# A change to a kernel

A Trainium2 kernel in Tile for eight cores. Each change is traced through the code before it is run; then its result is given, and at the end why.

## The inputs

From the reference program:

~~~python
D_MODEL = 2048
BATCH = 1
SEQ = 512
DEPTH = 2
GRID_W = 64
Q_BLOCK = 128
NORM_EPS = 1e-6
ROPE_THETA = 10000.0
NEG_INF = -1e30
A_HEADS = 8
A_DQK = 64
A_DV = 2 * A_DQK
A_WIDTH = A_HEADS * A_DV
B_HEADS = 8
B_NOPE = 128
B_ROPE = 64
B_DV = 128
B_Q_RANK = 768
B_KV_RANK = 512
B_WIDTH = B_HEADS * B_DV
C_HEADS = 8
C_DH = 128
C_WIDTH = C_HEADS * C_DH
NA_KH = 8
NA_KW = 16
D_HEADS = 8
D_KV_HEADS = 2
D_DH = 128
D_WIDTH = D_HEADS * D_DH
EVEN_SPLITS = (A_HEADS * 2 * A_DQK, A_HEADS * 2 * A_DQK, A_WIDTH, A_WIDTH,
               B_Q_RANK, B_KV_RANK, B_ROPE, B_WIDTH)
ODD_SPLITS = (C_WIDTH, C_WIDTH, C_WIDTH, C_WIDTH,
              D_HEADS * D_DH, D_KV_HEADS * D_DH, D_KV_HEADS * D_DH, D_WIDTH)
EVEN_IN = sum(EVEN_SPLITS)
ODD_IN = sum(ODD_SPLITS)
N_EVEN = (DEPTH + 1) // 2
N_ODD = DEPTH // 2
kernel_name = "hybrid_diffattn_mla_natten_axialgqa_encoder"
_drawn_inputs = setup_float32
def setup_float32(seed: int = 0) -> dict:
    key = jax.random.key(0)
    ks = jax.random.split(key, 20)
    def nrm(k, shape, scale):
        return jax.random.normal(k, shape, jnp.float32) * scale
    def gain(k, shape):
        return 1.0 + 0.02 * jax.random.normal(k, shape, jnp.float32)
    return {
        "x": nrm(ks[0], (BATCH, SEQ, D_MODEL), 1.0),
        "pre_norm": gain(ks[1], (DEPTH, D_MODEL)),
        "post_norm": gain(ks[2], (DEPTH, D_MODEL)),
        "even_w_in": nrm(ks[3], (N_EVEN, D_MODEL, EVEN_IN), D_MODEL ** -0.5),
        "even_w_out": nrm(ks[4], (N_EVEN, A_WIDTH + B_WIDTH, D_MODEL), (A_WIDTH + B_WIDTH) ** -0.5),
        "diff_lambda_q1": nrm(ks[5], (N_EVEN, A_DQK), 0.1),
        "diff_lambda_k1": nrm(ks[6], (N_EVEN, A_DQK), 0.1),
        "diff_lambda_q2": nrm(ks[7], (N_EVEN, A_DQK), 0.1),
        "diff_lambda_k2": nrm(ks[8], (N_EVEN, A_DQK), 0.1),
        "diff_subln": gain(ks[9], (N_EVEN, A_DV)),
        "mla_q_norm": gain(ks[10], (N_EVEN, B_Q_RANK)),
        "mla_w_uq": nrm(ks[11], (N_EVEN, B_Q_RANK, B_HEADS * (B_NOPE + B_ROPE)), B_Q_RANK ** -0.5),
        "mla_kv_norm": gain(ks[12], (N_EVEN, B_KV_RANK)),
        "mla_w_ukv": nrm(ks[13], (N_EVEN, B_KV_RANK, B_HEADS * (B_NOPE + B_DV)), B_KV_RANK ** -0.5),
        "odd_w_in": nrm(ks[14], (N_ODD, D_MODEL, ODD_IN), D_MODEL ** -0.5),
        "odd_w_out": nrm(ks[15], (N_ODD, C_WIDTH + D_WIDTH, D_MODEL), (C_WIDTH + D_WIDTH) ** -0.5),
        "na_rpb": nrm(ks[16], (N_ODD, C_HEADS, 2 * NA_KH - 1, 2 * NA_KW - 1), 0.1),
        "gqa_q_norm": gain(ks[17], (N_ODD, D_DH)),
        "gqa_k_norm": gain(ks[18], (N_ODD, D_DH)),
    }
def setup_float32(seed=0):
    import zlib
    import numpy as np
    out = dict(_drawn_inputs(seed))
    spreads = {}
    factors = {'diff_lambda_q1': 64.0,
     'mla_q_norm': 8.0,
     'mla_kv_norm': 8.0,
     'gqa_q_norm': 8.0,
     'gqa_k_norm': 8.0,
     'diff_lambda_k2': 3.291,
     'diff_subln': 5.172,
     'na_rpb': 6.976}
    for name, (base, spread) in spreads.items():
        noise = np.random.default_rng([zlib.crc32(name.encode()), seed]).standard_normal(out[name].shape)
        drawn = base * np.exp(spread * noise) if base else spread * noise
        out[name] = __import__('jax').numpy.asarray(drawn.astype(out[name].dtype))
    for name, factor in factors.items():
        out[name] = (out[name] * factor).astype(out[name].dtype)
    return out
def setup_inputs():
    return {k: jnp.asarray(v).astype(jnp.bfloat16) for k, v in setup_float32(0).items()}
~~~

## The kernel

This version passes the check below. Parts that the changes do not touch are left out, as marked.

~~~python
import math
import numpy as np
from concourse import mybir, bass
F32 = mybir.dt.float32
F16 = mybir.dt.float16
BF = mybir.dt.bfloat16
ACTF = mybir.ActivationFunctionType
OP = mybir.AluOpType
AX = mybir.AxisListType
GROUPS = [list(range(8))]
NBANK = {"a": 4, "s": 2, "w": 1, "o": 1}
def input_shard_spec():
    c = ("core_a", "core_b", "hbm")
    return {
        "mla_w_uq": (None, None, c),
        "mla_w_ukv": (None, None, c),
        "na_rpb": (None, c, None, None),
    }
def _consts():
    p = np.arange(128)
    ident = np.eye(128, dtype=np.float32)
    selh = (p[:, None] % 64 == p[None, :] % 64).astype(np.float32)
    sel8 = np.zeros((128, 8), np.float32)
    for r in range(64):
        sel8[r, r % 8] = 1.0
    kc = np.arange(64)[None, :]
    cc = (p % 64)[:, None]
    c0 = np.clip(cc - 8, 0, 48)
    mask = np.where((kc >= c0) & (kc < c0 + 16), 3e38, -1e30).astype(np.float32)
    flip = np.zeros((128, 64), np.float32)
    flip[np.arange(64), 63 - np.arange(64)] = 1.0
    f32 = np.concatenate([ident, selh, sel8, mask, flip], 1)
    t = np.arange(512, dtype=np.float64)
    inv = 10000.0 ** (-np.arange(32, dtype=np.float64) / 32)
    ang = t[None, :] * inv[:, None]
    cos, sin = np.cos(ang), np.sin(ang)
    tq = np.concatenate([cos, cos, -sin, sin], 0) * 192.0 ** -0.5
    cosd = np.concatenate([cos] * 4, 0)
    sind = np.concatenate([sin] * 4, 0)
    al = -np.abs(p[:, None] + 384 - np.arange(896)[None, :]).astype(np.float64)
    dupi = np.zeros((128, 128))
    dupr = np.zeros((128, 128))
    for m in range(128):
        i = m % 64
        dupi[i, m] = 1.0
        if i < 32:
            dupr[i + 32, m] = -1.0
        else:
            dupr[i - 32, m] = 1.0
    row, col = t // 64, t % 64
    ar, ac = row[:, None] * inv[None, :], col[:, None] * inv[None, :]
    dcos = np.concatenate([np.cos(ar), np.cos(ar), np.cos(ac), np.cos(ac)], 1)
    dsin = np.concatenate([-np.sin(ar), np.sin(ar), -np.sin(ac), np.sin(ac)], 1)
    dcos = dcos.reshape(4, 128, 128).transpose(1, 0, 2).reshape(128, 512)
    dsin = dsin.reshape(4, 128, 128).transpose(1, 0, 2).reshape(128, 512)
    f16 = np.concatenate([al, dupi, dupr, tq, cosd, sind, dcos, dsin], 1).astype(np.float16)
    return np.ascontiguousarray(f32), np.ascontiguousarray(f16)
def kernel(tc, ins, outs):
    nc = tc.nc
    V, S, P, T = nc.vector, nc.scalar, nc.gpsimd, nc.tensor
    ds = bass.ds
    pid = nc.partition_id()
    cf32, cf16 = _consts()
    cf32_d = nc.inline_tensor(cf32, name="cf32")
    cf16_d = nc.inline_tensor(cf16, name="cf16")
    slopes_d = nc.inline_tensor(
        np.repeat((2.0 ** (-np.arange(1, 9))).astype(np.float32)[:, None], 128, 1), name="slopes"
    )
    dq = cf16[:, 1152 + 1536:].reshape(128, 2, 4, 128)
    dq_d = nc.inline_tensor(np.ascontiguousarray(dq.transpose(2, 0, 1, 3)), name="dquart")
    NOSYNC = mybir.DependencyInfo(mybir.DependencyClass.NoSync, mybir.DependencyReason.DATA)
    SYNC = mybir.DependencyInfo(mybir.DependencyClass.Sync, mybir.DependencyReason.DATA)
    x = ins["x"]
    W0, W1 = ins["even_w_in"], ins["odd_w_in"]
    out = outs[0]
    EPS = 1e-6
    from contextlib import ExitStack
    es = ExitStack()
    with es:
        cp = es.enter_context(tc.sbuf_pool(name="cp", bufs=1))
        wp = es.enter_context(tc.sbuf_pool(name="wp", bufs=1))
        tp = es.enter_context(tc.sbuf_pool(name="tp", bufs=2))
        ps = es.enter_context(tc.psum_pool(name="ps", bufs=8))
        def bank(dt=F32, tag="w"):
            return ps.tile([128, 512 if dt == F32 else 1024], dt, name="bank" + tag, tag=tag, bufs=NBANK[tag])
        def after(ins_, other):
            tc.add_manual_dep(ins_.ins, other.ins.name, SYNC, reason="load pacing")
        xo = cp.tile([128, 1024], BF, name="xo", tag="xo")
        gpre1 = cp.tile([128, 1024], BF, name="gpre1", tag="gpre1")
        c32 = cp.tile([128, 392], F32, name="c32")
        for h in range(2):
            nc.sync.dma_start(out=xo[h * 64:(h + 1) * 64, :], in_=x[0, ds(pid * 64, 64), h * 1024:(h + 1) * 1024])
        S.dma_start(out=c32[:], in_=cf32_d[:, :])
        for h in range(2):
            S.dma_start(out=gpre1[h * 64:(h + 1) * 64, :],
                        in_=ins["pre_norm"][0:1, h * 1024:(h + 1) * 1024].broadcast_to([64, 1024]))
        def wcol(W, off, n):
            return W[0, :, ds(off, n)].rearrange("(k p) c -> p k c", p=128)
        pad = cp.tile([16, 127], BF, name="pad")
        V.memset(pad[:], 0.0)
        tt = cp.tile([64, 17, 64], BF, name="tt")
        P.memset(tt[:], 0.0)
        wcv = wp.tile([128, 16, 168], BF, name="wcv")
        wva = wp.tile([128, 16, 128], BF, name="wva")
        wqk = wp.tile([128, 16, 256], BF, name="wqk", tag="wqk")
        wg = wp.tile([128, 16, 256], BF, name="wg", tag="wg")
        nc.sync.dma_start(out=wcv[:, :, 0:96], in_=wcol(W0, pid * 96 + 4096, 96))
        nc.sync.dma_start(out=wcv[:, :, 96:160], in_=wcol(W0, pid * 64 + 4864, 64))
        nc.sync.dma_start(out=wcv[:, :, 160:168], in_=wcol(W0, pid * 8 + 5376, 8))
        paced = []
        def load(t_, src):
            paced.append(nc.sync.dma_start(out=t_, in_=src))
            return paced[-1]
        smalls = []
        def small_load(t_, src):
            smalls.append(nc.sync.dma_start(out=t_, in_=src))
        ld_k = load(wqk[:, :, 128:256], wcol(W0, pid * 128 + 1024, 128))
        nc.sync.dma_start(out=pad[0:15, 48:79], in_=ins["na_rpb"][0, 0, :, :])
        gcv = cp.tile([128, 160], BF, name="gcv")
        nc.sync.dma_start(out=gcv[:, 0:96], in_=ins["mla_q_norm"][0:1, ds(pid * 96, 96)].broadcast_to([128, 96]))
        nc.sync.dma_start(out=gcv[:, 96:160], in_=ins["mla_kv_norm"][0:1, ds(pid * 64, 64)].broadcast_to([128, 64]))
        slope = cp.tile([128, 1], F32, name="slope")
        nc.sync.dma_start(out=slope[:], in_=slopes_d[ds(pid, 1), :].rearrange("o p -> p o"))
        lam4 = cp.tile([128, 4, 64], BF, name="lam4")
        for i, nme in enumerate(("diff_lambda_q1", "diff_lambda_k1", "diff_lambda_q2", "diff_lambda_k2")):
            nc.sync.dma_start(out=lam4[:, i, :], in_=ins[nme][0:1, :].broadcast_to([128, 64]))
        subln = cp.tile([128, 128], BF, name="subln")
        nc.sync.dma_start(out=subln[:], in_=ins["diff_subln"][0:1, :].broadcast_to([128, 128]))
        c16 = cp.tile([128, cf16.shape[1]], F16, name="c16")
        nc.sync.dma_start(out=c16[:, 0:896], in_=cf16_d[:, 0:896])
        ld_q = load(wqk[:, :, 0:128], wcol(W0, pid * 128, 128))
        ld_v = load(wva[:], wcol(W0, pid * 128 + 2048, 128))
        ld_ga = load(wg[:, :, 0:128], wcol(W0, pid * 128 + 3072, 128))
        pad_d = nc.dram_tensor("rpb_pad", [16, 127], BF)
        ld_pad = nc.sync.dma_start(out=pad_d[:, :], in_=pad[:])
        ld_c = load(c16[:, 896:2688], cf16_d[:, 896:2688])
        wukv = wp.tile([128, 4, 256], BF, name="wukv")
        load(wukv[:], ins["mla_w_ukv"][0, :, :].rearrange("(p k) c -> p k c", k=4))
        wuq = wp.tile([128, 6, 256], BF, name="wuq")
# ... lines 140 to 144 left out
        small_load(tt[:, 1:16, :], bass.AP(a0.tensor, a0.offset, [[1, 64], [127, 15], [1, 64]]))
        ld_gb = load(wg[:, :, 128:256], wcol(W0, pid * 128 + 5440, 128))
        def wout(name, W, tag):
            w_ = wp.tile([128, 16, 256], BF, name=name, tag=tag)
            v_ = W[0, :, ds(pid * 256, 256)].rearrange("(k p) c -> p k c", p=128)
            for h in range(2):
                load(w_[:, h * 8:(h + 1) * 8, :], v_[:, h * 8:(h + 1) * 8, :])
            return w_
        wo1 = wout("wo1", ins["even_w_out"], "wo1")
        xr = cp.tile([128, 4, 256], BF, name="xr")
        small_load(xr[:], x[0, :, ds(pid * 256, 256)].rearrange("(t p) c -> p t c", p=128))
        gpost1 = cp.tile([128, 256], BF, name="gpost1")
        small_load(gpost1[:], ins["post_norm"][0:1, ds(pid * 256, 256)].broadcast_to([128, 256]))
        gpost2 = cp.tile([128, 256], BF, name="gpost2")
        small_load(gpost2[:], ins["post_norm"][1:2, ds(pid * 256, 256)].broadcast_to([128, 256]))
        g2row = cp.tile([2, 128], BF, name="g2row")
        small_load(g2row[:], ins["pre_norm"][1, ds(pid * 256, 256)].rearrange("(k p) -> k p", p=128))
        grp, qtr = pid // 4, pid % 4
        gkn = cp.tile([128, 2, 128], BF, name="gkn")
        small_load(gkn[:, 0, :], ins["gqa_q_norm"][0:1, :].broadcast_to([128, 128]))
        small_load(gkn[:, 1, :], ins["gqa_k_norm"][0:1, :].broadcast_to([128, 128]))
        dqt = cp.tile([128, 2, 128], F16, name="dqt")
        small_load(c16[:, 2688:3712], cf16_d[:, 2688:3712])
        small_load(dqt[:], dq_d[ds(qtr, 1), :, :, :].rearrange("o p a b -> p (o a) b"))
        w2v = wp.tile([128, 16, 256], BF, name="w2v")
        w2k = wp.tile([128, 16, 256], BF, name="w2k")
        w2c = wp.tile([128, 16, 256], BF, name="w2c")
        w2g = wp.tile([128, 16, 256], BF, name="w2g", tag="wg")
        load(w2v[:, :, 0:128], wcol(W1, pid * 128 + 2048, 128))
        load(w2v[:, :, 128:256], wcol(W1, pid * 128 + 4096, 128))
        load(w2k[:, :, 0:128], wcol(W1, grp * 128 + 5120, 128))
        n_mid = len(paced)
        load(w2k[:, :, 128:256], wcol(W1, grp * 128 + 5376, 128))
        n_early = len(paced)
# ... lines 179 to 182 left out
        wo2 = wout("wo2", ins["odd_w_out"], "wqk")
# ... lines 184 to 186 left out
        warm = cp.tile([1, 2], F32, name="warm")
# ... lines 188 to 193 left out
        def seg(n):
            a = o_[0]
            o_[0] += n
            return c16[:, a:a + n]
        alb, dupi, dupr, tq, cosd, sind, dcos, dsin = [seg(n) for n in (896, 128, 128, 512, 512, 512, 512, 512)]
        identh = cp.tile([128, 128], F16, name="identh")
        V.tensor_copy(identh[:], identf)
        mhalf = cp.tile([128, 8], F32, name="mhalf")
        P.memset(mhalf[:], -0.5)
        def powh(out_, in_, cols):
            P.tensor_tensor(out=out_, in0=in_, in1=mhalf[:, 0:cols], op=OP.pow)
        def rstd(out_, sum_, n, cols, eps=EPS):
            ms = tp.tile([128, 8], F32, name="ms", tag="ms")
            i_ = V.tensor_scalar(ms[:, 0:cols], sum_, 1.0 / n, eps, OP.mult, OP.add)
            powh(out_, ms[:, 0:cols], cols)
            return i_
        def gather(dst, src, pat, sem, **kw):
            return sem[0].remote_dma_broadcast_einops(dst, src, remote_sem=sem[1], repeat=pat, **kw)
        def gather1(pairs):
            with tc.collective(replica_groups=GROUPS, shared_outs=[p_[0] for p_ in pairs], sems=1) as cc:
                inc = 0
                for d_, s_, pat, kw in pairs:
                    inc += cc.remote_dma_broadcast_einops(d_, s_, remote_sem=cc.sems[0], repeat=pat, **kw)
                cc.wait_inc(cc.sems[0], inc, acquire=[p_[0] for p_ in pairs])
        def gather2(a, b):
            with tc.collective(replica_groups=GROUPS, shared_outs=[a[0][:], b[0][:]], sems=2) as cc:
                incs = [cc.remote_dma_broadcast_einops(d_[:], s_[:], remote_sem=cc.sems[n], repeat="R p t -> S p R t")
                        for n, (d_, s_) in enumerate((a, b))]
                for n, (d_, s_) in enumerate((a, b)):
                    cc.wait_inc(cc.sems[n], incs[n], acquire=[d_[:]])
        ssx = cp.tile([128, 2], F32, name="ssx")
        junk = tp.tile([128, 512], F16, name="junk", tag="junk")
        S.activation(junk[:], xo[:, 0:512], ACTF.Square, accum_out=ssx[:, 0:1])
        junkv = tp.tile([128, 512], F16, name="junkv", tag="junkv", bufs=1)
        V.tensor_tensor_reduce(out=junkv[:], in0=xo[:, 512:1024], in1=xo[:, 512:1024], scale=1.0, scalar=0.0,
                               op0=OP.mult, op1=OP.add, accum_out=ssx[:, 1:2])
# ... lines 230 to 232 left out
        r0 = cp.tile([128, 1], F32, name="r0")
        rstd(r0[:], pr_[:, 0:1], 2048, 1)
        h16 = cp.tile([128, 1024], F16, name="h16", tag="h16")
        hs = cp.tile([128, 4, 64, 4], F16, name="hs", tag="hs")
        HT = wp.tile([128, 4, 8, 64, 4], F16, name="HT", tag="HT")
# ... lines 238 to 245 left out
        with tc.collective(replica_groups=GROUPS, shared_outs=[HT[:]], sems=4) as cc:
# ... lines 247 to 250 left out
            for i in range(4):
                cc.wait_inc(cc.sems[i], incs[i], acquire=[HT[:, i, :, :, :]])
        def wkt(i, c):
            return (c % 2) * 8 + 2 * i + c // 2
# ... lines 255 to 269 left out
        lj = tp.tile([128, 64], F32, name="lj")
        lsum = cp.tile([128, 2], F32, name="lsum")
# ... lines 272 to 274 left out
        lexp = cp.tile([128, 2], F32, name="lexp")
        S.activation(lexp[:], lsum[:], ACTF.Exp)
        lam_init = 0.8 - 0.6 * math.exp(0.0)
        nlam = cp.tile([128, 1], F32, name="nlam")
        V.tensor_sub(nlam[:], lexp[:, 1:2], lexp[:, 0:1])
        V.tensor_scalar_add(nlam[:], nlam[:], -lam_init)
        irho = cp.tile([128, 1], F32, name="irho")
        V.tensor_scalar(irho[:], nlam[:], -1.0, None, OP.mult)
        V.tensor_tensor(out=irho[:], in0=irho[:], in1=nlam[:], op=OP.max)
        V.tensor_scalar_max(irho[:], irho[:], 1.0)
        V.reciprocal(irho[:], irho[:])
        lrs = cp.tile([128, 2], F32, name="lrs")
        V.tensor_copy(lrs[:, 0:1], irho[:])
        V.tensor_tensor(out=lrs[:, 1:2], in0=nlam[:], in1=irho[:], op=OP.mult)
        epsr = cp.tile([128, 1], F32, name="epsr")
        V.tensor_scalar(epsr[:], irho[:], irho[:], EPS, OP.mult, OP.mult)
        alt = cp.tile([128, 896], F16, name="alt")
        V.tensor_scalar(alt[:], alb, slope[:, 0:1], None, OP.mult)
        sublg = cp.tile([128, 128], F32, name="sublg")
        V.tensor_scalar_mul(sublg[:], subln[:], 0.5 * (1.0 - lam_init))
        const_es.close()
        def proj_T(w, n0, at={}):
            pp = bank(tag="a")
            for n in range(16):
                if n in at:
                    at[n]()
                i, c = n // 4, n % 4
                T.matmul(pp[:], w[:, wkt(i, c), n0:n0 + 128], HT[:, i, :, :, c], start=(n == 0), stop=(n == 15))
            return pp
        def proj_tok(w, n0, ts=range(4), pp=None):
            pp = pp or bank(tag="a")
            for t in ts:
                for i in range(4):
                    for c in range(4):
                        T.matmul(pp[:, t * 128:(t + 1) * 128], HT[:, i, 2 * t:2 * t + 2, :, c], w[:, wkt(i, c), n0:n0 + 128],
                                 start=(i + c == 0), stop=(i + c == 6))
            return pp
        def gate(pg, name, u=None):
            th = tp.tile([128, 512], F16, name="th" + name, tag="th")
            S.activation(th[:], pg[:], ACTF.Tanh, scale=0.5)
            if u is None:
                u = cp.tile([128, 512], F16, name="u" + name)
            V.scalar_tensor_tensor(out=u[:], in0=th[:], scalar=1.0, in1=pg[:], op0=OP.add, op1=OP.mult)
            return u
        ORDERED = {mybir.EngineType.PE, mybir.EngineType.Activation, mybir.EngineType.DVE}
        region = ExitStack()
        region.enter_context(tc.manual_schedule(engines=ORDERED))
        ssum = cp.tile([128, 8], F32, name="ssum")
        def latv(t, a, b):
            return latp[t // 2][:, (t % 2) * 168 + a:(t % 2) * 168 + b]
        for t in range(4):
            junk = tp.tile([128, 512], F16, name="junk", tag="junk")
            S.activation(junk[:, 0:96], latv(t, 0, 96), ACTF.Square, accum_out=ssum[:, t:t + 1])
            last_ss = S.activation(junk[:, 96:160], latv(t, 96, 160), ACTF.Square, accum_out=ssum[:, 4 + t:5 + t])
        cx = cp.tile([128, 4, 168], F16, name="cx")
        for t in range(4):
            S.activation(cx[:, t, 160:168], latv(t, 160, 168), ACTF.Copy)
        kT = cp.tile([128, 512], F16, name="kT")
        S.activation(kT[:], proj_T(wqk, 128)[:], ACTF.Copy)
        qT = cp.tile([128, 512], F16, name="qT")
        S.activation(qT[:], proj_T(wqk, 0)[:], ACTF.Copy, scale=0.125)
        sg1 = cp.tile([128, 8, 8], F32, name="sg1")
        gather1([(sg1[:], ssum[:], "R p c -> S p R c", {})])
        tot = cp.tile([128, 8], F32, name="tot")
# ... lines 339 to 341 left out
        rq = cp.tile([128, 8], F32, name="rq")
# ... lines 343 to 353 left out
        cqs = cp.tile([96, 512], F16, name="cqs")
        cks = cp.tile([72, 512], F16, name="cks")
# ... lines 356 to 360 left out
        cq = cp.tile([128, 6, 512], F16, name="cq", tag="cq")
        ckv = cp.tile([128, 4, 512], F16, name="ckv", tag="ckv")
        krg = cp.tile([64, 512], F16, name="krg")
# ... lines 364 to 366 left out
        vA = cp.tile([128, 4, 128], F16, name="vA")
        V.tensor_copy(vA[:].rearrange("p t c -> p (t c)"), proj_tok(wva, 0)[:])
        uAg = cp.tile([128, 4, 128], F16, name="uAg")
        ga = [None]
        def gate_a(n):
            ga[0] = proj_tok(wg, 0, (2 * n, 2 * n + 1), ga[0])
        def gate_a_out():
            uA = gate(ga[0], "A")
            V.tensor_tensor(out=uAg[:], in0=uA[:].rearrange("p (t c) -> p t c", t=4),
                            in1=sublg[:].unsqueeze(1).to_broadcast([128, 4, 128]), op=OP.mult)
        ogA = cp.tile([128, 512], F16, name="ogA")
        sA = [dict() for _ in range(4)]
        def a_scores(t):
            tsl = slice(t * 128, (t + 1) * 128)
            mx = tp.tile([128, 2], F32, name="mx", tag="mx", bufs=5)
            sm = tp.tile([128, 2], F32, name="sm", tag="sm", bufs=5)
            pr = []
            for m in range(2):
                pS = bank(tag="s")
                T.matmul(pS[:], qT[m * 64:(m + 1) * 64, tsl], kT[m * 64:(m + 1) * 64, :], start=True, stop=True)
                sb = tp.tile([128, 512], F32, name="sS", tag="sS%d" % m)
                V.tensor_tensor_reduce(out=sb[:], in0=pS[:], in1=alt[:, 384 - 128 * t:896 - 128 * t], scale=-1.0,
                                       scalar=3e38, op0=OP.add, op1=OP.min, accum_out=mx[:, m:m + 1])
                p_ = tp.tile([128, 512], F16, name="pA", tag="pA%d" % m, bufs=3)
# ... lines 391 to 393 left out
        def a_diag(t):
            rs = tp.tile([128, 2], F32, name="rs", tag="rs", bufs=3)
            V.reciprocal(rs[:], sA[t]["sm"][:])
            dg = tp.tile([128, 2, 128], F16, name="dgA", tag="dgA")
            for m in range(2):
                V.tensor_scalar(dg[:, m, :], identh[:], rs[:, m:m + 1], lrs[:, m:m + 1], OP.mult, OP.mult)
            sA[t].update(dg=dg)
        def a_weights(t):
            pr, dg = sA[t]["pr"], sA[t]["dg"]
            pW = bank()
            for kt in range(4):
                for m in range(2):
                    T.matmul(pW[:, kt * 128:(kt + 1) * 128], pr[m][:, kt * 128:(kt + 1) * 128], dg[:, m, :],
                             start=(m == 0), stop=(m == 1))
            wT = tp.tile([128, 512], F16, name="wT", tag="wT")
            S.activation(wT[:], pW[:], ACTF.Copy)
            sA[t].update(wT=wT)
        def a_values(t):
            wT = sA[t]["wT"]
            po = bank(tag="o")
            for kt in range(4):
                T.matmul(po[:, 0:128], wT[:, kt * 128:(kt + 1) * 128], vA[:, kt, :], start=(kt == 0), stop=(kt == 3))
            so = tp.tile([128, 1], F32, name="so", tag="so", bufs=4)
            osb = tp.tile([128, 128], F32, name="osb", tag="osb", bufs=4)
            junk = tp.tile([128, 512], F16, name="junk", tag="junk")
            S.activation(junk[:, 0:128], po[:, 0:128], ACTF.Square, accum_out=so[:])
            S.activation(osb[:], po[:, 0:128], ACTF.Copy)
            sA[t].update(so=so, osb=osb)
        def a_norm(t):
            ro = tp.tile([128, 1], F32, name="ro", tag="ro", bufs=4)
            rstd(ro[:], sA[t]["so"][:], 128, 1, eps=epsr[:, 0:1])
            sA[t].update(ro=ro)
        def a_gate(t):
            og = tp.tile([128, 128], F16, name="og", tag="og", bufs=3)
            V.scalar_tensor_tensor(out=og[:], in0=sA[t]["osb"][:], scalar=sA[t]["ro"][:], in1=uAg[:, t, :], op0=OP.mult, op1=OP.mult)
            sA[t].update(og=og)
        def a_out(t):
            pt = bank(F16)
            T.transpose(pt[:, 0:128], sA[t]["og"][:], identh[:])
            S.activation(ogA[:, t * 128:(t + 1) * 128], pt[:, 0:128], ACTF.Copy)
        OTA = wp.tile([128, 8, 512], F16, name="OTA", tag="OTA")
        last_og = [None]
        def attn_T(name, smm, v, uT, bias=None):
            og_ = cp.tile([128, 512], F16, name="og" + name)
            d_ = [dict() for _ in range(4)]
            po_ = [None]
            def scores(t):
                pS = bank(tag="s")
                smm(t, pS)
                d_[t].update(pS=pS)
            def probs(t):
                pS = d_[t]["pS"]
                mx = tp.tile([128, 2], F32, name="mx" + name, tag="mx", bufs=5)
                sm = tp.tile([128, 2], F32, name="sm" + name, tag="sm", bufs=5)
                p_ = tp.tile([128, 512], F16, name="p" + name, tag="pA%d" % (t % 2), bufs=3)
                if bias is not None:
                    sb = tp.tile([128, 512], F32, name="sS" + name, tag="sS%d" % (t % 2))
                    V.tensor_tensor_reduce(out=sb[:], in0=pS[:], in1=bias(t), scale=-1.0, scalar=3e38, op0=OP.add,
                                           op1=OP.min, accum_out=mx[:, 0:1])
                    S.activation(p_[:], sb[:], ACTF.Exp, bias=mx[:, 0:1], scale=-1.0, accum_out=sm[:, 0:1])
                else:
                    V.reduce_max(mx[:, 0:1], pS[:], AX.X, negate=True)
                    S.activation(p_[:], pS[:], ACTF.Exp, bias=mx[:, 0:1], accum_out=sm[:, 0:1])
                d_[t].update(p=p_, sm=sm)
            def diag(t):
                sm = d_[t]["sm"]
                V.reciprocal(sm[:, 1:2], sm[:, 0:1])
                dg = tp.tile([128, 128], F16, name="dg" + name, tag="dg" + name)
                V.tensor_scalar(dg[:], identh[:], sm[:, 1:2], 0.5, OP.mult, OP.mult)
                d_[t].update(dg=dg)
            def weights(t):
                p_, dg = d_[t]["p"], d_[t]["dg"]
                pT = bank()
                for kt in range(4):
                    T.matmul(pT[:, kt * 128:(kt + 1) * 128], p_[:, kt * 128:(kt + 1) * 128], dg[:], start=True, stop=True)
                wT = tp.tile([128, 512], F16, name="wT" + name, tag="wT")
                S.activation(wT[:], pT[:], ACTF.Copy)
                d_[t].update(wT=wT)
            def values(t):
                wT = d_[t]["wT"]
                if t % 2 == 0:
                    po_[0] = bank(tag="o")
                o0 = (t % 2) * 128
                for kt in range(4):
                    T.matmul(po_[0][:, o0:o0 + 128], v(kt), wT[:, kt * 128:(kt + 1) * 128], start=(kt == 0), stop=(kt == 3))
                if t % 2 == 1:
                    h2 = slice((t // 2) * 256, (t // 2) * 256 + 256)
                    last_og[0] = V.tensor_tensor(out=og_[:, h2], in0=po_[0][:, 0:256], in1=uT[:, h2], op=OP.mult)
            return og_, ((0, 0, scores), (1, 0, probs), (2, 0, diag), (2, 1, weights), (3, 1, values))
        def pipeline(tasks, fill, post):
            last = max(n + t_[0][-1][0] for n, t_ in enumerate(tasks) if t_)
            for step in range(last + 1):
                for late in (0, 1):
                    for k in range(8):
                        for n, t_ in enumerate(tasks):
                            if t_ and k < len(t_[0]) and t_[0][k][1] == late and n + t_[0][k][0] == step:
                                t_[0][k][2](t_[1])
                    if late == 0:
                        for f in fill.get(step, ()):
                            f()
                for f in post.get(step, ()):
                    f()
        a_stages = ((0, 0, a_scores), (2, 0, a_diag), (2, 1, a_weights), (3, 1, a_values), (4, 1, a_norm), (5, 1, a_gate),
                    (6, 1, a_out))
        kn = cp.tile([128, 512], F16, name="kn")
        vB = cp.tile([128, 4, 128], F16, name="vB")
        kr1 = cp.tile([128, 512], F32, name="kr1", tag="xo")
        kr2 = cp.tile([128, 512], F32, name="kr2", tag="gpre1")
        kpe = cp.tile([128, 512], F16, name="kpe")
        qn = cp.tile([128, 512], F16, name="qn")
        qp = cp.tile([128, 512], F16, name="qp")
        uB = cp.tile([128, 512], F16, name="uB")
        mb = {}
        def mla_kv():
            pkn = mb["kn"] = bank(tag="a")
            for k in range(4):
                T.matmul(pkn[:], wukv[:, k, 0:128], ckv[:, k, :], start=(k == 0), stop=(k == 3))
            pv = mb["v"] = bank(tag="a")
            for t in range(4):
                for k in range(4):
                    T.matmul(pv[:, t * 128:(t + 1) * 128], ckv[:, k, t * 128:(t + 1) * 128], wukv[:, k, 128:256],
                             start=(k == 0), stop=(k == 3))
        def mla_kv_out():
            V.tensor_copy(kn[:], mb["kn"][:])
            S.activation(vB[:].rearrange("p t c -> p (t c)"), mb["v"][:], ACTF.Copy)
        def mla_rope_k():
            for nme, w_ in (("r1", dupi), ("r2", dupr)):
                mb[nme] = bank(tag="a")
                T.matmul(mb[nme][:], w_[0:64, :], krg[:], start=True, stop=True)
        def mla_rope_out():
            V.tensor_tensor(out=kr1[:], in0=mb["r1"][:], in1=cosd, op=OP.mult)
            V.tensor_tensor(out=kr2[:], in0=mb["r2"][:], in1=sind, op=OP.mult)
            P.tensor_tensor(out=kpe[:], in0=kr1[:], in1=kr2[:], op=OP.add)
        def mla_q(n):
            pq_ = mb["q%d" % n] = bank(tag="a")
            for k in range(6):
                T.matmul(pq_[:], wuq[:, k, n * 128:(n + 1) * 128], cq[:, k, :], start=(k == 0), stop=(k == 5))
        def mla_qn_out():
            S.activation(qn[:], mb["q0"][:], ACTF.Copy, scale=192.0 ** -0.5)
        def mla_qp_out():
            V.tensor_tensor(out=qp[:], in0=mb["q1"][:], in1=tq, op=OP.mult)
        gb = [None]
        def gate_b(n):
            if n == 0:
                gb[0] = bank(tag="a")
            for k in range(8 * n, 8 * n + 8):
                i, c = k // 4, k % 4
                T.matmul(gb[0][:], wg[:, wkt(i, c), 128:256], HT[:, i, :, :, c], start=(k == 0), stop=(k == 15))
        def smm_b(t, pS):
            T.matmul(pS[:], qn[:, t * 128:(t + 1) * 128], kn[:], start=True, stop=False)
            T.matmul(pS[:], qp[:, t * 128:(t + 1) * 128], kpe[:], start=False, stop=True)
        def out_half(pm, O_, wo, w0, ts, first):
            for t in ts:
                if len(pm) <= t:
                    pm.append(bank(tag="a"))
                for r in range(8):
                    m_ = T.matmul(pm[t][:, 0:256], O_[:, r, t * 128:(t + 1) * 128], wo[:, w0 + r, :],
                                  start=(first and r == 0), stop=(not first and r == 7))
            return m_
        ogB, b_stages = attn_T("B", smm_b, lambda kt: vB[:, kt, :], uB)
        pm = []
        OTB = wp.tile([128, 8, 512], F16, name="OTB", tag="OTB")
        L = lambda f, *a: (lambda: f(*a))
        pipeline([(a_stages, t) for t in range(4)] + [None] + [(b_stages, t) for t in range(4)],
                 {0: [L(gate_a, 0)], 1: [L(gate_a, 1)], 2: [mla_kv], 3: [mla_rope_k, L(mla_q, 0)], 4: [L(mla_q, 1)],
                  5: [L(gate_b, 0)], 6: [L(gate_b, 1)]},
                 {1: [gate_a_out], 2: [mla_kv_out], 3: [mla_rope_out, mla_qn_out], 4: [mla_qp_out],
                  6: [lambda: gate(gb[0], "B", uB)]})
        gather2((OTA, ogA), (OTB, ogB))
        ah = out_half(pm, OTA, wo1, 0, range(4), True)
        region.close()
        after(paced[n_mid], last_og[0])
        st1 = cp.tile([128, 16], F32, name="st1")
        for t in range(4):
            junkv = tp.tile([128, 512], F16, name="junkv", tag="junkv", bufs=1)
            xx = V.tensor_tensor_reduce(out=junkv[:, 0:256], in0=xr[:, t, :], in1=xr[:, t, :], scale=1.0, scalar=0.0,
                                        op0=OP.mult, op1=OP.add, accum_out=st1[:, 12 + t:13 + t])
            tc.add_manual_dep(xx.ins, last_og[0].ins.name, NOSYNC, reason="behind the attention")
        g2p = cp.tile([128, 2], F32, name="g2p")
        identb = cp.tile([2, 2], BF, name="identb")
        V.tensor_copy(identb[:], c32[0:2, 0:2])
        gp = bank(BF)
        gt_ = T.transpose(gp[:, 0:2], g2row[:, :], identb[:])
        tc.add_manual_dep(gt_.ins, ah.ins.name, NOSYNC, reason="behind the attention")
        V.tensor_copy(g2p[:], gp[:, 0:2])
        bh = out_half(pm, OTB, wo1, 8, range(4), False)
        mg = cp.tile([128, 4, 256], F32, name="mg", tag="mg")
        def sq(src, acc):
            junk = tp.tile([128, 512], F16, name="junk", tag="junk")
            S.activation(junk[:, 0:256], src, ACTF.Square, accum_out=acc)
        for t in range(4):
            V.tensor_tensor(out=mg[:, t, :], in0=pm[t][:, 0:256], in1=gpost1[:], op=OP.mult)
            sq(pm[t][:, 0:256], st1[:, t:t + 1])
            sq(mg[:, t, :], st1[:, 4 + t:5 + t])
            junkv = tp.tile([128, 256], F32, name="junkf", tag="junkf")
            V.tensor_tensor_reduce(out=junkv[:, 0:256], in0=mg[:, t, :], in1=xr[:, t, :], scale=1.0, scalar=0.0,
                                   op0=OP.mult, op1=OP.add, accum_out=st1[:, 8 + t:9 + t])
        flipb = cp.tile([64, 64], BF, name="flipb")
        V.tensor_copy(flipb[:], c32[0:64, 328:392])
        ttm = cp.tile([128, 16, 64], BF, name="ttm")
        for h in range(2):
            pt_ = bank()
            for par in range(2):
                fl = T.matmul(pt_[par * 64:(par + 1) * 64, :], flipb[:],
                              tt[:, 1 - par + 8 * h:9 - par + 8 * h, :], start=True, stop=True)
                tc.add_manual_dep(fl.ins, bh.ins.name, NOSYNC, reason="while the statistics are exchanged")
            V.tensor_tensor(out=ttm[:, 8 * h:8 * h + 8, :], in0=pt_[:].rearrange("p (a b) -> p a b", a=8),
                            in1=maskc.unsqueeze(1).to_broadcast([128, 8, 64]), op=OP.min)
        sg2 = cp.tile([128, 8, 16], F32, name="sg2")
        gather1([(sg2[:], st1[:], "R p c -> S p R c", {})])
        tt2 = cp.tile([128, 16], F32, name="tt2")
        V.tensor_reduce(out=tt2[:], in_=sg2[:].rearrange("p r c -> p c r"), axis=AX.X, op=OP.add)
        rm = cp.tile([128, 4], F32, name="rm")
        rstd(rm[:], tt2[:, 0:4], 2048, 4)
        q1 = cp.tile([128, 4], F32, name="q1")
        V.tensor_tensor(out=q1[:], in0=tt2[:, 4:8], in1=rm[:], op=OP.mult)
        V.scalar_tensor_tensor(out=q1[:], in0=tt2[:, 8:12], scalar=2.0, in1=q1[:], op0=OP.mult, op1=OP.add)
        V.tensor_tensor(out=q1[:], in0=q1[:], in1=rm[:], op=OP.mult)
        V.tensor_tensor(out=q1[:], in0=q1[:], in1=tt2[:, 12:16], op=OP.add)
        r2 = cp.tile([128, 4], F32, name="r2")
        ms2_ = rstd(r2[:], q1[:], 2048, 4)
        x1 = cp.tile([128, 4, 256], F32, name="x1")
        h2_ = cp.tile([128, 4, 256], F16, name="h2_", tag="h16")
        hs2 = cp.tile([128, 4, 2, 128], F16, name="hs2", tag="hs")
        HT2 = wp.tile([128, 4, 8, 2, 128], F16, name="HT2", tag="HT")
        for t in range(4):
            xi = V.scalar_tensor_tensor(out=x1[:, t, :], in0=mg[:, t, :], scalar=rm[:, t:t + 1], in1=xr[:, t, :], op0=OP.mult, op1=OP.add)
            tc.add_manual_dep(xi.ins, ms2_.ins.name, NOSYNC, reason="the norm chain first")
        for t in range(4):
            S.activation(h2_[:, t, :], x1[:, t, :], ACTF.Copy, scale=r2[:, t:t + 1])
            hp = bank(F16, tag="swso"[t])
            for k in range(2):
                T.transpose(hp[:, k * 128:(k + 1) * 128], h2_[:, t, k * 128:(k + 1) * 128], identh[:])
            V.tensor_tensor(out=hs2[:, t, :, :], in0=hp[:, 0:256].rearrange("p (k t) -> p k t", k=2),
                            in1=g2p[:].unsqueeze(2).to_broadcast([128, 2, 128]), op=OP.mult)
        with tc.collective(replica_groups=GROUPS, shared_outs=[HT2[:]], sems=4) as cc:
            incs = []
            for t in range(4):
                incs.append(cc.remote_dma_broadcast_einops(
                    HT2[:, t, :, :, :], hs2[:, t, :, :], remote_sem=cc.sems[t], repeat="R p k t -> S p R k t"))
            for t in range(4):
                cc.wait_inc(cc.sems[t], incs[t], acquire=[HT2[:, t, :, :, :]])
        KS = [(k // 2, k % 2, k) for k in range(16)]
        pvq = [bank(tag="a") for _ in range(2)]
        first2 = None
        def vq_tile(t):
            for r, kk, k in KS:
                mm_ = T.matmul(pvq[t // 2][:, (t % 2) * 256:(t % 2) * 256 + 256], HT2[:, t, r, kk, :], w2v[:, k, :],
                               start=(k == 0), stop=(k == 15))
            return mm_
        region = ExitStack()
        region.enter_context(tc.manual_schedule(engines=ORDERED))
# ... lines 646 to 648 left out
        hq = cp.tile([128, 16, 128], F16, name="hq", tag="cq")
        V.tensor_copy(hq[:], HT2[:, ds(qtr, 1), :, :, :].rearrange("p o r k t -> p (o r k) t"))
        pkv = bank(tag="a")
        for r, kk, k in KS:
            T.matmul(pkv[:, 0:256], hq[:, k, :], w2k[:, k, :], start=(k == 0), stop=(k == 15))
        vq_tile(3)
        def swap32(ap):
            return ap.rearrange("p (g b c) -> p g b c", b=2, c=32)
        def rope_tok(dst, src, cosT, sinT, n, name):
            rt = tp.tile([128, 512], F16, name="rt" + name, tag="rt", bufs=1)
            sv, sn, rv = swap32(src), swap32(sinT), swap32(rt[:, 0:n])
            V.tensor_tensor(out=rv[:, :, 0, :], in0=sv[:, :, 1, :], in1=sn[:, :, 0, :], op=OP.mult)
            V.tensor_tensor(out=rv[:, :, 1, :], in0=sv[:, :, 0, :], in1=sn[:, :, 1, :], op=OP.mult)
            r3 = tp.tile([128, 512], F16, name="r3" + name, tag="r3", bufs=1)
            V.tensor_tensor(out=r3[:, 0:n], in0=src, in1=cosT, op=OP.mult)
            V.tensor_tensor(out=dst, in0=r3[:, 0:n], in1=rt[:, 0:n], op=OP.add)
        kvs = cp.tile([128, 256], F16, name="kvs")
        ssk = tp.tile([128, 1], F32, name="ssk")
        junk = tp.tile([128, 512], F16, name="junk", tag="junk")
        S.activation(junk[:, 0:128], pkv[:, 0:128], ACTF.Square, accum_out=ssk[:])
        rk = cp.tile([128, 1], F32, name="rk")
        rstd(rk[:], ssk[:], 128, 1)
        kg = tp.tile([128, 512], F16, name="kg", tag="kg", bufs=1)
        V.scalar_tensor_tensor(out=kg[:, 0:128], in0=pkv[:, 0:128], scalar=rk[:], in1=gkn[:, 1, :], op0=OP.mult, op1=OP.mult)
        kro = tp.tile([128, 512], F16, name="kro", tag="kro")
        rope_tok(kro[:, 0:128], kg[:, 0:128], dqt[:, 0, :], dqt[:, 1, :], 128, "k")
        S.activation(kvs[:, 128:256], pkv[:, 128:256], ACTF.Copy)
        kvg = cp.tile([128, 8, 256], F16, name="kvg", tag="ckv")
        kvd = cp.tile([128, 4, 256], F16, name="kvd")
        def kv_send():
            pkT = bank(F16)
            T.transpose(pkT[:, 0:128], kro[:, 0:128], identh[:])
            S.activation(kvs[:, 0:128], pkT[:, 0:128], ACTF.Copy)
            gather1([(kvg[:], kvs[:], "R p c -> S p R c", {})])
        vC = cp.tile([128, 4, 128], F16, name="vC")
        ssq = cp.tile([128, 4], F32, name="ssq")
        rqd = cp.tile([128, 4], F32, name="rqd")
        qg = tp.tile([128, 512], F16, name="qg", tag="kg", bufs=1)
        for b in range(2):
            bv = pvq[b][:].rearrange("p (t c) -> p t c", t=2)
            S.activation(vC[:, 2 * b:2 * b + 2, :], bv[:, :, 0:128], ACTF.Copy)
            for t in (2 * b, 2 * b + 1):
                junk = tp.tile([128, 512], F16, name="junk", tag="junk")
                S.activation(junk[:, 0:128], bv[:, t % 2, 128:256], ACTF.Square, accum_out=ssq[:, t:t + 1])
        mq = tp.tile([128, 8], F32, name="mq", tag="ms")
        V.tensor_scalar(mq[:, 0:4], ssq[:], 1.0, 128.0 * EPS, OP.mult, OP.add)
        powh(rqd[:], mq[:, 0:4], 4)
        for t in range(4):
            V.scalar_tensor_tensor(out=qg[:, t * 128:(t + 1) * 128], in0=pvq[t // 2][:, (t % 2) * 256 + 128:(t % 2) * 256 + 256],
                                   scalar=rqd[:, t:t + 1], in1=gkn[:, 0, :], op0=OP.mult, op1=OP.mult)
        qro = tp.tile([128, 512], F16, name="qro", tag="kro")
        rope_tok(qro[:], qg[:], dcos, dsin, 512, "q")
        def proj2_T(w, n0, at={}):
            pp = bank(tag="a")
            for r, kk, k in KS:
                if k in at:
                    at[k]()
                T.matmul(pp[:], w[:, k, n0:n0 + 128], HT2[:, :, r, kk, :], start=(k == 0), stop=(k == 15))
            return pp
        kc = cp.tile([128, 512], F16, name="kc")
        S.activation(kc[:], proj2_T(w2c, 0, {8: kv_send})[:], ACTF.Copy)
        qd = cp.tile([128, 512], F16, name="qd")
        def qd_out():
            qdp = bank(F16)
            for t in range(4):
                T.transpose(qdp[:, t * 128:(t + 1) * 128], qro[:, t * 128:(t + 1) * 128], identh[:])
            V.tensor_copy(qd[:], qdp[:, 0:512])
        qc = cp.tile([128, 512], F16, name="qc")
        S.activation(qc[:], proj2_T(w2c, 128, {10: qd_out})[:], ACTF.Copy, scale=128.0 ** -0.5)
        V.tensor_copy(kvd[:], kvg[:, ds(grp * 4, 4), :])
        uD = cp.tile([128, 512], F16, name="uD")
        uC = cp.tile([128, 512], F16, name="uC")
        g2 = {}
        def gate2(name, n0, u, n):
            if n == 0:
                g2[name] = bank(tag="a")
            for r, kk, k in KS[8 * n:8 * n + 8]:
                T.matmul(g2[name][:], w2g[:, k, n0:n0 + 128], HT2[:, :, r, kk, :], start=(k == 0), stop=(k == 15))
        def smm_d(t, pS):
            T.matmul(pS[:], qd[:, t * 128:(t + 1) * 128], kvd[:, :, 0:128], start=True, stop=True)
        ogD, d_stages = attn_T("D", smm_d, lambda kt: kvd[:, kt, 128:256], uD)
        OTD = wp.tile([128, 8, 512], F16, name="OTD", tag="OTA")
        def smm_c(t, pS):
            T.matmul(pS[:], qc[:, t * 128:(t + 1) * 128], kc[:], start=True, stop=True)
        ogC, c_stages = attn_T("C", smm_c, lambda kt: vC[:, kt, :], uC,
                     bias=lambda t: ttm[:, 7 - 2 * t:15 - 2 * t, :].rearrange("p a b -> p (a b)"))
        OTC = wp.tile([128, 8, 512], F16, name="OTC", tag="OTB")
        pm = []
        pipeline([(d_stages, t) for t in range(4)] + [(c_stages, t) for t in range(4)],
                 {0: [L(gate2, "D", 128, uD, 0)], 1: [L(gate2, "D", 128, uD, 1)], 2: [L(gate2, "C", 0, uC, 0)],
                  3: [L(gate2, "C", 0, uC, 1)]},
                 {1: [lambda: gate(g2["D"], "D", uD)], 3: [lambda: gate(g2["C"], "C", uC)]})
        gather2((OTD, ogD), (OTC, ogC))
        out_half(pm, OTD, wo2, 8, range(4), True)
        region.close()
        out_half(pm, OTC, wo2, 0, range(4), False)
        mg2 = cp.tile([128, 4, 256], F32, name="mg2", tag="mg")
        st2 = cp.tile([128, 4], F32, name="st2")
        for t in range(4):
            sq(pm[t][:, 0:256], st2[:, t:t + 1])
            V.tensor_tensor(out=mg2[:, t, :], in0=pm[t][:, 0:256], in1=gpost2[:], op=OP.mult)
        sg3 = cp.tile([128, 8, 4], F32, name="sg3")
        gather1([(sg3[:], st2[:], "R p c -> S p R c", {})])
        tt3 = cp.tile([128, 4], F32, name="tt3")
        V.tensor_reduce(out=tt3[:], in_=sg3[:].rearrange("p r c -> p c r"), axis=AX.X, op=OP.add)
        rm2 = cp.tile([128, 4], F32, name="rm2")
        rstd(rm2[:], tt3[:], 2048, 4)
        y = cp.tile([128, 4, 256], BF, name="y")
        Y = wp.tile([128, 4, 8, 256], BF, name="Y", tag="HT")
        for t in range(4):
            V.scalar_tensor_tensor(out=y[:, t, :], in0=mg2[:, t, :], scalar=rm2[:, t:t + 1], in1=x1[:, t, :], op0=OP.mult, op1=OP.add)
        with tc.collective(replica_groups=GROUPS, shared_outs=[Y[:]], sems=4) as cc:
            incs = []
            for t in range(4):
                incs.append(cc.remote_dma_broadcast_einops(Y[:, t, :, :], y[:, t, :], remote_sem=cc.sems[t],
                                                           repeat="R p c -> S p R c"))
            for t in range(4):
                cc.wait_inc(cc.sems[t], incs[t], acquire=[Y[:, t, :, :]])
        for t in range(4):
            nc.sync.dma_start(out=out[0, t * 128:(t + 1) * 128, :], in_=Y[:, t, :, :].rearrange("p r c -> p (r c)"))
~~~

## The check

Each version is built for the chip and then run in the instruction-level simulator with its race detector on. The run must end, and the outputs must be finite and agree with the reference within bounds. A version can fail by a data race, a semaphore race, a deadlock, NaN or inf, wrong values, a read of memory that it has not written, or a refusal by the build. The simulator fills memory that was never written with NaN and refuses most reads of bytes that still belong to an earlier tile. Tile gives a tile its slot at its first write; tiles of one tag take their slots in the order in which the code first writes them, while other ready work may be reordered; a deadlock over slots is found when the kernel is built.

## Change 1, to the kernel above

~~~diff
--- before.py
+++ after.py
@@ -1,6 +1,7 @@
 import math
 import numpy as np
 from concourse import mybir, bass
+from concourse.libnrt import PhysicalAddress, get_dma_mask_from_physical, logical_to_physical_core_id
 F32 = mybir.dt.float32
 F16 = mybir.dt.float16
 BF = mybir.dt.bfloat16
@@ -60,6 +61,7 @@
     V, S, P, T = nc.vector, nc.scalar, nc.gpsimd, nc.tensor
     ds = bass.ds
     pid = nc.partition_id()
+    pid_sp = nc.sync.partition_id()
     cf32, cf16 = _consts()
     cf32_d = nc.inline_tensor(cf32, name="cf32")
     cf16_d = nc.inline_tensor(cf16, name="cf16")
@@ -550,6 +552,14 @@
                     m_ = T.matmul(pm[t][:, 0:256], O_[:, r, t * 128:(t + 1) * 128], wo[:, w0 + r, :],
                                   start=(first and r == 0), stop=(not first and r == 7))
             return m_
+        def out_part(pm, get, wo, w0, ts, first):
+            for t in ts:
+                if len(pm) <= t:
+                    pm.append(bank(tag="a"))
+                for r in range(8):
+                    m_ = T.matmul(pm[t][:, 0:256], get(r, t), wo[:, w0 + r, :],
+                                  start=(first and r == 0), stop=(not first and r == 7))
+            return m_
         ogB, b_stages = attn_T("B", smm_b, lambda kt: vB[:, kt, :], uB)
         pm = []
         OTB = wp.tile([128, 8, 512], F16, name="OTB", tag="OTB")
@@ -732,37 +742,57 @@
             T.matmul(pS[:], qc[:, t * 128:(t + 1) * 128], kc[:], start=True, stop=True)
         ogC, c_stages = attn_T("C", smm_c, lambda kt: vC[:, kt, :], uC,
                      bias=lambda t: ttm[:, 7 - 2 * t:15 - 2 * t, :].rearrange("p a b -> p (a b)"))
-        OTC = wp.tile([128, 8, 512], F16, name="OTC", tag="OTB")
+        OTC = wp.tile([128, 2, 8, 256], F16, name="OTC", tag="OTB")
         pm = []
         pipeline([(d_stages, t) for t in range(4)] + [(c_stages, t) for t in range(4)],
                  {0: [L(gate2, "D", 128, uD, 0)], 1: [L(gate2, "D", 128, uD, 1)], 2: [L(gate2, "C", 0, uC, 0)],
                   3: [L(gate2, "C", 0, uC, 1)]},
                  {1: [lambda: gate(g2["D"], "D", uD)], 3: [lambda: gate(g2["C"], "C", uC)]})
-        gather2((OTD, ogD), (OTC, ogC))
-        out_half(pm, OTD, wo2, 8, range(4), True)
+        with tc.collective(replica_groups=GROUPS, shared_outs=[OTD[:], OTC[:]], sems=3) as cc:
+            parts = [(OTD[:], ogD[:])] + [(OTC[:, h], ogC[:, h * 256:(h + 1) * 256]) for h in range(2)]
+            incs = [cc.remote_dma_broadcast_einops(d_, s_, remote_sem=cc.sems[n], repeat="R p t -> S p R t")
+                    for n, (d_, s_) in enumerate(parts)]
+            for n, (d_, s_) in enumerate(parts):
+                cc.wait_inc(cc.sems[n], incs[n], acquire=[d_])
+        get_d = lambda r, t: OTD[:, r, t * 128:(t + 1) * 128]
+        get_c = lambda r, t: OTC[:, t // 2, r, (t % 2) * 128:(t % 2) * 128 + 128]
+        for ts in ((0, 1), (2, 3)):
+            out_part(pm, get_d, wo2, 8, ts, True)
+            out_part(pm, get_c, wo2, 0, ts, False)
         region.close()
-        out_half(pm, OTC, wo2, 0, range(4), False)
         mg2 = cp.tile([128, 4, 256], F32, name="mg2", tag="mg")
-        st2 = cp.tile([128, 4], F32, name="st2")
-        for t in range(4):
-            sq(pm[t][:, 0:256], st2[:, t:t + 1])
+        Y = wp.tile([128, 4, 8, 256], BF, name="Y", tag="HT")
+        st2 = [cp.tile([128, 2], F32, name=f"st2{h}") for h in range(2)]
+        sg3 = [cp.tile([128, 8, 2], F32, name=f"sg3{h}") for h in range(2)]
+        tt3 = [cp.tile([128, 2], F32, name=f"tt3{h}") for h in range(2)]
+        rm2 = [cp.tile([128, 2], F32, name=f"rm2{h}") for h in range(2)]
+        y = [cp.tile([128, 256], BF, name=f"y{t}") for t in range(4)]
+        for t in range(4):
+            sq(pm[t][:, 0:256], st2[t // 2][:, t % 2:t % 2 + 1])
             V.tensor_tensor(out=mg2[:, t, :], in0=pm[t][:, 0:256], in1=gpost2[:], op=OP.mult)
-        sg3 = cp.tile([128, 8, 4], F32, name="sg3")
-        gather1([(sg3[:], st2[:], "R p c -> S p R c", {})])
-        tt3 = cp.tile([128, 4], F32, name="tt3")
-        V.tensor_reduce(out=tt3[:], in_=sg3[:].rearrange("p r c -> p c r"), axis=AX.X, op=OP.add)
-        rm2 = cp.tile([128, 4], F32, name="rm2")
-        rstd(rm2[:], tt3[:], 2048, 4)
-        y = cp.tile([128, 4, 256], BF, name="y")
-        Y = wp.tile([128, 4, 8, 256], BF, name="Y", tag="HT")
-        for t in range(4):
-            V.scalar_tensor_tensor(out=y[:, t, :], in0=mg2[:, t, :], scalar=rm2[:, t:t + 1], in1=x1[:, t, :], op0=OP.mult, op1=OP.add)
-        with tc.collective(replica_groups=GROUPS, shared_outs=[Y[:]], sems=4) as cc:
-            incs = []
+        with tc.collective(replica_groups=GROUPS, shared_outs=[g_[:] for g_ in sg3], sems=2) as cc:
+            incs = [cc.remote_dma_broadcast_einops(sg3[h][:], st2[h][:], remote_sem=cc.sems[h], repeat="R p c -> S p R c")
+                    for h in range(2)]
+            for h in range(2):
+                cc.wait_inc(cc.sems[h], incs[h], acquire=[sg3[h][:]])
+        for h in range(2):
+            V.tensor_reduce(out=tt3[h][:], in_=sg3[h][:].rearrange("p r c -> p c r"), axis=AX.X, op=OP.add)
+            rstd(rm2[h][:], tt3[h][:], 2048, 2)
+            for t in (2 * h, 2 * h + 1):
+                V.scalar_tensor_tensor(out=y[t][:], in0=mg2[:, t, :], scalar=rm2[h][:, t % 2:t % 2 + 1], in1=x1[:, t, :],
+                                       op0=OP.mult, op1=OP.add)
+        with tc.collective(replica_groups=GROUPS, shared_outs=[Y[:]], sems=4, stream="rows") as cc:
             for t in range(4):
-                incs.append(cc.remote_dma_broadcast_einops(Y[:, t, :, :], y[:, t, :], remote_sem=cc.sems[t],
-                                                           repeat="R p c -> S p R c"))
+                for arm in tc.SwitchCoreId([mybir.EngineType.Pool]):
+                    rank = arm.logical % 8
+                    phys = [logical_to_physical_core_id(arm.logical % 128 - rank + r, arm.node_id_4, trn_type="TRN2")
+                            for r in range(8)]
+                    masks = [get_dma_mask_from_physical(p_, phys[0]) for p_ in phys]
+                    pa = PhysicalAddress.from_phys(phys[0])
+                    cc.remote_dma(Y[:, t, rank, :], y[t][:], remote_sem=cc.sems[t], pid=pa.pnc, routing_id=pa.rid,
+                                  dma_engine_mask=masks[rank])
+                    if rank == 0:
+                        cc.wait_inc(cc.sems[t], sum(m.bit_count() for m in masks), acquire=[Y[:, t, :, :]])
+        with tc.If(pid_sp == 0):
             for t in range(4):
-                cc.wait_inc(cc.sems[t], incs[t], acquire=[Y[:, t, :, :]])
-        for t in range(4):
-            nc.sync.dma_start(out=out[0, t * 128:(t + 1) * 128, :], in_=Y[:, t, :, :].rearrange("p r c -> p (r c)"))
+                nc.sync.dma_start(out=out[0, t * 128:(t + 1) * 128, :], in_=Y[:, t, :, :].rearrange("p r c -> p (r c)"))
~~~

### Trace

1. Hunks, in order.
 - Import of `PhysicalAddress`, `get_dma_mask_from_physical`, `logical_to_physical_core_id`.
 - `pid_sp = nc.sync.partition_id()`, a second core id, on the sync engine.
 - `out_part`: `out_half` with the stationary slice taken from `get(r, t)`. Banks of tag "a".
 - `OTC` becomes `[128, 2, 8, 256]` under tag "OTB".
 - `gather2` is replaced by one collective with three semaphores. Projections D and C now run by pairs of t, all before `region.close()`.
 - `st2`, `sg3`, `tt3`, `rm2` become two tiles each, `y` four tiles. `Y` keeps its shape and tag "HT" but is declared earlier. One collective with two semaphores carries the statistics.
 - The Y broadcast becomes a `remote_dma` inside `tc.SwitchCoreId`, towards `phys[0]`, with the wait in rank 0's arm only.
 - Output stores go under `tc.If(pid_sp == 0)`.

2. OTC shape and index. Before: 8 x 512 F16 = 8192 bytes per partition. After: 2 x 8 x 256 x 2 = 8192 bytes. Writes: h = 0 sends `ogC[:, 0:256]` into `OTC[:, 0]`, a [128, 8, 256] view; h = 1 sends `ogC[:, 256:512]` into `OTC[:, 1]`. Reads use `OTC[:, t // 2, r, (t % 2) * 128:(t % 2) * 128 + 128]`. t = 0 reads half 0 columns 0:128; t = 1 half 0, 128:256; t = 2 half 1, 0:128; t = 3 half 1, 128:256, which are tokens 384 to 511 of `ogC`. Each matches the old slice `t * 128`.

3. Do the three waits cover the reads? `parts` has OTD on semaphore 0 and the halves of OTC on 1 and 2; each `wait_inc` names its own `incs[n]` and its own `acquire=[d_]`. The halves are disjoint. The matmuls of t = 0, 1 need semaphores 0 and 1; those of t = 2, 3 need 0 and 2. Separate semaphores per transfer avoid the shared-count hazard that the Trainium skill describes under why a DMA increments its semaphore by 16: with two DMAs in flight on one semaphore, a wait can pass before the first has landed.

4. Does the accumulation survive the new order? For ts = (0, 1): `out_part(..., get_d, wo2, 8, ts, True)` appends `pm[0]` and starts it at r = 0, then the same for `pm[1]`; `get_c` with first False never starts and stops at r = 7. Then ts = (2, 3) finds `len(pm)` equal to 2, so `pm[2]` and `pm[3]` are appended. Each t has its own bank, so a start in `pm[2]` clears bits in another bank than `pm[0]`. The PSUM page of the Trainium skill limits the clear to the 2 KiB bank times the written quadrants. Weight rows stay 8 + r for D and r for C. The sum has 16 terms as before.

5. Can four "a" banks hang? The earlier holders are the two `proj2_T` banks, read by the copies into `kc` and `qc`, and `g2["D"]` and `g2["C"]`, read by `gate` at post steps 1 and 3, well before. `pm[0]` to `pm[3]` fill the four slots, and nothing later requests tag "a". OTC matmuls now sit in the ordered region, on PE behind those for D. They wait for arrivals of `ogC`, produced earlier in the pipeline, and no ordered instruction needed for `ogC` comes after them. No cycle.

6. Statistics. `sq(pm[t][:, 0:256], st2[t // 2][:, t % 2:t % 2 + 1])`: t = 0 writes st2[0] column 0, t = 1 column 1, t = 2 st2[1] column 0, t = 3 column 1. Each column is written before the send. `sg3[h]` is [128, 8, 2] against source [128, 2], as the pattern "R p c -> S p R c" requires. The reduction to `[128, 2]`, then `rstd(rm2[h][:], tt3[h][:], 2048, 2)`, uses two columns of `ms` and of `mhalf`. The scalar `rm2[h][:, t % 2:t % 2 + 1]` for t = 3 is rm2[1] column 1. All correct.

7. Do the comprehension tiles share one slot of a bufs=1 pool? Their names differ (`st20`, `st21`, `y0` to `y3`). Within the printed code `og_ = cp.tile(..., name="og" + name)` keeps ogD and ogC live together in the same pool under one variable, which works only if an explicit name is the tag. No printed name collides. Growth is a few hundred bytes with padding at most.

8. Y slot. First writes of Y come after HT2 under tag "HT". On core 0 a peer's row could arrive while HT2 is still read? The peer's `y[t]` needs `rm2[t // 2]`, which needs `sg3` rows from all eight cores, core 0 among them. Core 0 sends `st2` after its `sq` of pm, whose matmuls follow every `gate2`, projection and `vq_tile` read of HT2 in the ordered PE stream; the `hq` copy feeds that chain too. So data order covers it for both h, besides `shared_outs=[Y[:]]`, which declares the buffer.

9. The arms. For each t and arm, `rank = arm.logical % 8`, `phys` lists the eight cores of that group, and the destination is `Y[:, t, rank, :]`, [128, 256], from `y[t][:]` of the same shape and dtype. Ranks 0 to 7 fill disjoint rows. Destination core is always `phys[0]`. Column order `p r c` gives channel r * 256 + c, as each core owns `pid * 256`.

10. Semaphore count on core 0. Sender r uses `masks[r]`; the waiter expects `sum(m.bit_count() for m in masks)`, all eight senders. If a transfer increments once per engine in its mask, semaphore t ends at exactly that sum. The return value of `remote_dma` is not used, whereas the broadcasts returned their own increments, so this factor is not confirmed by printed code. Too large an expectation would hang, too small would race. The formula follows from the mask handed to the same call and is consistent with one completion write per engine. Cores 1 to 7 receive nothing on `cc.sems[t]` here, and their arms hold no `wait_inc`.

11. Deadlock on Pool? Core 0's arm for t = 0 sends, then waits for peers' t = 0. Peers' arms hold no `wait_inc`. Peers' y0 depends on sg3[0] alone. Even if the arm for t = 0 precedes the `powh` for h = 1 on core 0, peers' row 0 does not need core 0's later work, as both statistics are sent before their waits in the previous collective. No cycle.

12. Do removed waits leave a reader open? The old waits for Y existed on every core; now only rank 0's arm has a `wait_inc`. The sole reader of Y is the store loop under `tc.If(pid_sp == 0)`, on core 0, ordered after `acquire=[Y[:, t, :, :]]`. Cores 1 to 7 never read Y, so their unwritten Y is harmless. `pid_sp` is a sync-engine value and the stores are `nc.sync`, so the condition lives on the right engine.

13. Outputs of cores 1 to 7. These cores no longer store to `out`. Before, each core stored the full result. If the comparison reads each core's copy, seven would be unwritten. The printed check speaks only of outputs agreeing with the reference and does not say per core. The Trainium skill does not say either. This remains open; no line shows a failure.

14. Weighing. Tiling, accumulation, statistics, slot reuse and waits close on printed lines. The riskiest new access is the remote write of `Y[:, t, rank, :]` on core 0 with its hand-formed count, closed by `sum(m.bit_count() for m in masks)` over the same masks that the sends use. The open points are that count, an ill-matched ready protocol for a one-destination collective, and the outputs of seven cores. No certain fault was found, so a pass is the forecast.

Verdict before the run: it passes the check (chance of passing: 66 in 100).

### Result

The version passed the check.

## Why change 1 passed

A near version read memory that it had not written, or went out of bounds:

~~~text
concourse.bass_interp.WorkerFailure: Worker process crashed during simulation: 2 (exit code 1), 3 (exit code 1), 4 (exit code 1), 5 (exit code 1), 6 (exit code 1), 7 (exit code 1), 8 (exit code 1)
Worker 2 raised RuntimeError: Attempt to read data for sbuf tensor Y_1620 (id: 280) accessed memory that's potentially conflicting with
- HT2_1093 (line 627, id: 199)
(The other workers' errors are in this exception's `raised`, and on stderr.)
~~~

From that version to this one:

~~~diff
--- before.py
+++ after.py
@@ -62,4 +62,5 @@
     ds = bass.ds
     pid = nc.partition_id()
+    pid_sp = nc.sync.partition_id()
     cf32, cf16 = _consts()
     cf32_d = nc.inline_tensor(cf32, name="cf32")
@@ -793,4 +794,5 @@
                     if rank == 0:
                         cc.wait_inc(cc.sems[t], sum(m.bit_count() for m in masks), acquire=[Y[:, t, :, :]])
-        for t in range(4):
-            nc.sync.dma_start(out=out[0, t * 128:(t + 1) * 128, :], in_=Y[:, t, :, :].rearrange("p r c -> p (r c)"))
+        with tc.If(pid_sp == 0):
+            for t in range(4):
+                nc.sync.dma_start(out=out[0, t * 128:(t + 1) * 128, :], in_=Y[:, t, :, :].rearrange("p r c -> p (r c)"))
~~~

The place most likely to break is the read of `Y` on cores that receive nothing. Every arm sends to `phys[0]`, so on the other seven cores no row of `Y` ever arrives. Only `rank == 0` announces a count on `cc.sems[t]`; the join after the arms pads the other arms up to that count, so an unguarded store on those cores is not held back either. `Y` has tag "HT", the slot of `HT2`, so there those bytes still belong to `HT2`.

The line that keeps this right is `with tc.If(pid_sp == 0):` around the stores. The stores are the only readers of `Y`, and they are issued on `nc.sync`, the engine from which `pid_sp` is taken. On core 0 `acquire=[Y[:, t, :, :]]` holds each store until the announced count is in.

The near version stored on every core. Its message says so: a read of `Y_1620` "potentially conflicting with" `HT2_1093`. Seven workers crashed, numbered 2 to 8; likely worker 1 is core 0, the only one that received `Y`. The rule, that most reads of bytes still belonging to an earlier tile are refused, comes from the stated check, and the message shows it for this store. The two differing places, the new `pid_sp` and the guard, are all that separates the runs.

On a chip. No chip run of this version is shown, and a pass in the simulator leaves that open.

The trace in hindsight. The forecast was right. Step 12 decided it: "Cores 1 to 7 never read Y", because the guard leaves core 0 as the sole reader; it called their `Y` unwritten, and the message adds that the bytes still belong to `HT2`.

Step 11 is false in "then waits for peers' t = 0": `wait_inc` by default executes nothing and holds no engine, so the arm only declares a count. Its finding of no cycle stands. Step 5 is inexact in "on PE behind those for D": the loop over `ts` puts the C matmuls of t = 0, 1 before the D matmuls of t = 2, 3. No cycle follows from that order.

The pass settles the doubts of steps 10 and 13 for the check: the hand-formed count was accepted, and seven cores without a store do not fail. Step 7 rested on an inference from `ogD` and `ogC` about names as tags, step 10 on one increment per engine in the mask.

To carry over. When a broadcast is narrowed to one destination core, check that every later read of the buffer runs only on that core, since elsewhere no row arrives and, unless that core wrote the buffer itself, its bytes still belong to the earlier tile of its tag or were never written.
